# Hi/lo split of the normalised activations taken straight from the PSUM transposes, plus a retuned filler and transpose schedule

A Trainium2 kernel in raw Bass, reviewed for correctness before it was run.

## The reference

~~~python
import jax, jax.numpy as jnp
from jax import lax
import numpy as np
D_MODEL = 1024
BATCH = 1
SEQ = 512
DEPTH = 1
HEAD_DIM = 64
DSA_HEADS = 8
DSA_LATENT = 128
IDX_HEADS = 8
IDX_DIM = 32
DSA_TOPK_MAX = 256
NSA_HEADS = 8
NSA_KV_HEADS = 2
NSA_GROUP = NSA_HEADS // NSA_KV_HEADS
CMP_LEN = 32
CMP_STRIDE = 16
CMP_HIDDEN = 128
SLC_LEN = 64
SLC_TOPN = 16
WINDOW = 512
FORCE_BONUS = 1e6
Q_BLOCK = 128
D_FF = 4 * D_MODEL
RMS_EPS = 1e-6
NEG_INF = -1e30
WIDTH_A = DSA_HEADS * HEAD_DIM
WIDTH_B = NSA_HEADS * HEAD_DIM
NSA_KV_W = NSA_KV_HEADS * HEAD_DIM
COL_SIZES = (WIDTH_A, DSA_LATENT, IDX_HEADS * IDX_DIM, IDX_DIM, IDX_HEADS,
             WIDTH_B, 6 * NSA_KV_W, 3 * NSA_HEADS, 2 * D_MODEL)
D_IN = WIDTH_A + DSA_LATENT + IDX_HEADS * IDX_DIM + IDX_DIM + IDX_HEADS + WIDTH_B + 6 * NSA_KV_W + 3 * NSA_HEADS + 2 * D_MODEL
kernel_name = "hybrid_dsa_nsa_gated_block"
def rms_norm(x, g):
    xf = x.astype(jnp.float32)
    y = xf * lax.rsqrt(jnp.mean(xf * xf, axis=-1, keepdims=True) + RMS_EPS)
    return (y * g.astype(jnp.float32)).astype(x.dtype)
def alibi_slopes(n_heads):
    return jnp.asarray(2.0 ** (-8.0 * np.arange(1, n_heads + 1) / n_heads), dtype=jnp.float32)
def masked_softmax(s, valid):
    p = jax.nn.softmax(jnp.where(valid, s, NEG_INF), axis=-1)
    return jnp.where(valid, p, 0.0)
def split_cols(a, sizes):
    out, start = [], 0
    for n in sizes:
        out.append(a[..., start:start + n])
        start += n
    return out
def to_blocks(a, nb):
    return a.reshape((a.shape[0], nb, Q_BLOCK) + a.shape[2:]).swapaxes(0, 1)
def from_blocks(a):
    a = a.swapaxes(0, 1)
    return a.reshape((a.shape[0], a.shape[1] * a.shape[2]) + a.shape[3:])
def dsa_mixer(q, c_kv, q_idx, k_idx, w_idx, g_q, g_k, g_lat, w_uk, w_uv):
    B, S = q.shape[0], q.shape[1]
    nb = S // Q_BLOCK
    topk = min(DSA_TOPK_MAX, S // 4)
    c = rms_norm(c_kv, g_lat)
    k = rms_norm(c @ w_uk, g_k)
    v = c @ w_uv
    q = rms_norm(q, g_q)
    w_idx = w_idx * (IDX_HEADS ** -0.5 * IDX_DIM ** -0.5)
    slopes = alibi_slopes(DSA_HEADS)
    bi = jnp.arange(B)[:, None, None]
    s_pos = jnp.arange(S)
    def block(args):
        qb, qib, wb, start = args
        t = start + jnp.arange(Q_BLOCK)
        logits = jnp.einsum('bthd,bsd->bths', qib, k_idx).astype(jnp.float32)
        score = jnp.einsum('bths,bth->bts', jax.nn.relu(logits), wb.astype(jnp.float32))
        score = jnp.where((s_pos[None, :] <= t[:, None])[None], score, -jnp.inf)
        _, idx = lax.top_k(score, topk)
        ks = k[bi, idx]
        vs = v[bi, idx]
        dist = (t[None, :, None] - idx).astype(jnp.float32)
        s = jnp.einsum('bthd,btkd->bthk', qb, ks).astype(jnp.float32) * (HEAD_DIM ** -0.5)
        s = s - slopes[None, None, :, None] * dist[:, :, None, :]
        p = masked_softmax(s, (dist >= 0)[:, :, None, :])
        return jnp.einsum('bthk,btkd->bthd', p.astype(vs.dtype), vs)
    starts = jnp.arange(nb, dtype=jnp.int32) * Q_BLOCK
    out = lax.map(block, (to_blocks(q, nb), to_blocks(q_idx, nb), to_blocks(w_idx, nb), starts))
    return from_blocks(out).reshape(B, S, WIDTH_A)
def nsa_mixer(q, kv, gates, g_q, g_kc, g_ks, g_kw, pe_cmp, phi_k1, phi_k2, phi_v1, phi_v2):
    B, S = q.shape[0], q.shape[1]
    KH, G, dh = NSA_KV_HEADS, NSA_GROUP, HEAD_DIM
    nb = S // Q_BLOCK
    scale = dh ** -0.5
    q = rms_norm(q.reshape(B, S, KH, G, dh), g_q)
    k_c, v_c, k_s, v_s, k_w, v_w = [a.reshape(B, S, KH, dh) for a in split_cols(kv, (NSA_KV_W,) * 6)]
    k_s = rms_norm(k_s, g_ks)
    k_w = rms_norm(k_w, g_kw)
    slopes = alibi_slopes(NSA_HEADS).reshape(KH, G)
    pos = jnp.arange(S)
    n_cmp = (S - CMP_LEN) // CMP_STRIDE + 1
    cmp_start = jnp.arange(n_cmp) * CMP_STRIDE
    blk_pos = cmp_start[:, None] + jnp.arange(CMP_LEN)[None, :]
    def compress(a, w1, w2):
        blocks = a[:, blk_pos] + pe_cmp[None, None, :, None, :]
        blocks = blocks.transpose(0, 1, 3, 2, 4).reshape(B, n_cmp, KH, CMP_LEN * dh)
        return jax.nn.gelu(blocks @ w1) @ w2
    kc = rms_norm(compress(k_c, phi_k1, phi_k2), g_kc)
    vc = compress(v_c, phi_v1, phi_v2)
    valid_c = (cmp_start + CMP_LEN - 1)[None, :] <= pos[:, None]
    s_c = jnp.einsum('bsgqd,bcgd->bsgqc', q, kc).astype(jnp.float32) * scale
    p_c = masked_softmax(s_c, valid_c[None, :, None, None, :])
    o_cmp = jnp.einsum('bsgqc,bcgd->bsgqd', p_c.astype(vc.dtype), vc)
    n_slc = S // SLC_LEN
    slc_start = jnp.arange(n_slc) * SLC_LEN
    overlap = ((cmp_start[:, None] < slc_start[None, :] + SLC_LEN)
               & (cmp_start[:, None] + CMP_LEN > slc_start[None, :])).astype(jnp.float32)
    imp = jnp.einsum('bsgqc,cj->bsgj', p_c, overlap)
    cur = pos // SLC_LEN
    blk = jnp.arange(n_slc)
    future = blk[None, :] > cur[:, None]
    forced = (blk[None, :] == 0) | (blk[None, :] == cur[:, None]) | (blk[None, :] == cur[:, None] - 1)
    imp = jnp.where(future[None, :, None, :], -jnp.inf,
                    imp + jnp.where(forced, FORCE_BONUS, 0.0)[None, :, None, :])
    n_top = min(SLC_TOPN, n_slc)
    _, sel = lax.top_k(imp, n_top)
    kb = k_s.reshape(B, n_slc, SLC_LEN, KH, dh).transpose(0, 3, 1, 2, 4)
    vb = v_s.reshape(B, n_slc, SLC_LEN, KH, dh).transpose(0, 3, 1, 2, 4)
    kw_pad = jnp.pad(k_w, ((0, 0), (WINDOW, 0), (0, 0), (0, 0)))
    vw_pad = jnp.pad(v_w, ((0, 0), (WINDOW, 0), (0, 0), (0, 0)))
    bi = jnp.arange(B)[:, None, None, None]
    gi = jnp.arange(KH)[None, None, :, None]
    win_len = WINDOW + Q_BLOCK
    def block(args):
        qb, selb, start = args
        t = start + jnp.arange(Q_BLOCK)
        ks = kb[bi, gi, selb]
        vs = vb[bi, gi, selb]
        kpos = selb[..., None] * SLC_LEN + jnp.arange(SLC_LEN)
        dist = (t[None, :, None, None, None] - kpos).astype(jnp.float32)
        s = jnp.einsum('btgqd,btgnld->btgqnl', qb, ks).astype(jnp.float32) * scale
        s = s - slopes[None, None, :, :, None, None] * dist[:, :, :, None]
        s = s.reshape(B, Q_BLOCK, KH, G, n_top * SLC_LEN)
        valid = (dist >= 0).reshape(B, Q_BLOCK, KH, 1, n_top * SLC_LEN)
        p = masked_softmax(s, valid).reshape(B, Q_BLOCK, KH, G, n_top, SLC_LEN)
        o_slc = jnp.einsum('btgqnl,btgnld->btgqd', p.astype(vs.dtype), vs)
        kw = lax.dynamic_slice_in_dim(kw_pad, start, win_len, axis=1)
        vw = lax.dynamic_slice_in_dim(vw_pad, start, win_len, axis=1)
        wpos = start - WINDOW + jnp.arange(win_len)
        wd = t[:, None] - wpos[None, :]
        wvalid = (wd >= 0) & (wd < WINDOW) & (wpos[None, :] >= 0)
        s_w = jnp.einsum('btgqd,bsgd->btgqs', qb, kw).astype(jnp.float32) * scale
        s_w = s_w - slopes[None, None, :, :, None] * wd.astype(jnp.float32)[None, :, None, None, :]
        p_w = masked_softmax(s_w, wvalid[None, :, None, None, :])
        o_win = jnp.einsum('btgqs,bsgd->btgqd', p_w.astype(vw.dtype), vw)
        return o_slc, o_win
    starts = jnp.arange(nb, dtype=jnp.int32) * Q_BLOCK
    o_slc, o_win = lax.map(block, (to_blocks(q, nb), to_blocks(sel, nb), starts))
    o_slc = from_blocks(o_slc)
    o_win = from_blocks(o_win)
    g = jax.nn.sigmoid(gates.reshape(B, S, KH, G, 3))
    o = g[..., 0:1] * o_cmp + g[..., 1:2] * o_slc + g[..., 2:3] * o_win
    return o.reshape(B, S, WIDTH_B)
def setup_inputs(seed: int = 0) -> dict:
    key = jax.random.key(seed)
    ks = jax.random.split(key, 24)
    f32 = jnp.float32
    L, dh = DEPTH, HEAD_DIM
    def nrm(k, shape, scale):
        return jax.random.normal(k, shape, f32) * scale
    def gain(k, n):
        return 1.0 + 0.05 * jax.random.normal(k, (DEPTH, n), f32)
    return {
        "x": nrm(ks[0], (BATCH, SEQ, D_MODEL), 1.0),
        "g_mix": gain(ks[1], D_MODEL),
        "w_in": nrm(ks[2], (L, D_MODEL, D_IN), D_MODEL ** -0.5),
        "g_q_a": gain(ks[3], dh),
        "g_k_a": gain(ks[4], dh),
        "g_lat_a": gain(ks[5], DSA_LATENT),
        "w_uk_a": nrm(ks[6], (L, DSA_LATENT, dh), DSA_LATENT ** -0.5),
        "w_uv_a": nrm(ks[7], (L, DSA_LATENT, dh), DSA_LATENT ** -0.5),
        "g_q_b": gain(ks[8], dh),
        "g_kc_b": gain(ks[9], dh),
        "g_ks_b": gain(ks[10], dh),
        "g_kw_b": gain(ks[11], dh),
        "pe_cmp_b": nrm(ks[12], (L, CMP_LEN, dh), 0.1),
        "phi_k1_b": nrm(ks[13], (L, CMP_LEN * dh, CMP_HIDDEN), (CMP_LEN * dh) ** -0.5),
        "phi_k2_b": nrm(ks[14], (L, CMP_HIDDEN, dh), CMP_HIDDEN ** -0.5),
        "phi_v1_b": nrm(ks[15], (L, CMP_LEN * dh, CMP_HIDDEN), (CMP_LEN * dh) ** -0.5),
        "phi_v2_b": nrm(ks[16], (L, CMP_HIDDEN, dh), CMP_HIDDEN ** -0.5),
        "w_up_a": nrm(ks[17], (L, WIDTH_A, D_MODEL), WIDTH_A ** -0.5),
        "w_up_b": nrm(ks[18], (L, WIDTH_B, D_MODEL), WIDTH_B ** -0.5),
        "w_out": nrm(ks[19], (L, D_MODEL, D_MODEL), D_MODEL ** -0.5),
        "g_mlp": gain(ks[20], D_MODEL),
        "w_ff1": nrm(ks[21], (L, D_MODEL, D_FF), D_MODEL ** -0.5),
        "w_ff2": nrm(ks[22], (L, D_FF, D_MODEL), D_FF ** -0.5),
    }
def reference(x, g_mix, w_in, g_q_a, g_k_a, g_lat_a, w_uk_a, w_uv_a, g_q_b, g_kc_b, g_ks_b, g_kw_b,
              pe_cmp_b, phi_k1_b, phi_k2_b, phi_v1_b, phi_v2_b, w_up_a, w_up_b, w_out, g_mlp, w_ff1, w_ff2):
    B, S = x.shape[0], x.shape[1]
    for l in range(DEPTH):
        h = rms_norm(x, g_mix[l])
        proj = h @ w_in[l]
        q_a, c_a, qi_a, ki_a, wi_a, q_b, kv_b, gate_b, gate_m = split_cols(proj, COL_SIZES)
        o_a = dsa_mixer(q_a.reshape(B, S, DSA_HEADS, HEAD_DIM), c_a,
                        qi_a.reshape(B, S, IDX_HEADS, IDX_DIM), ki_a, wi_a,
                        g_q_a[l], g_k_a[l], g_lat_a[l], w_uk_a[l], w_uv_a[l])
        o_b = nsa_mixer(q_b, kv_b, gate_b, g_q_b[l], g_kc_b[l], g_ks_b[l], g_kw_b[l],
                        pe_cmp_b[l], phi_k1_b[l], phi_k2_b[l], phi_v1_b[l], phi_v2_b[l])
        gate_a_m, gate_b_m = split_cols(gate_m, (D_MODEL, D_MODEL))
        merged = jax.nn.sigmoid(gate_a_m) * (o_a @ w_up_a[l]) + jax.nn.sigmoid(gate_b_m) * (o_b @ w_up_b[l])
        x = x + merged @ w_out[l]
        h2 = rms_norm(x, g_mlp[l])
        x = x + jnp.square(jax.nn.relu(h2 @ w_ff1[l])) @ w_ff2[l]
    return x
_drawn_inputs = setup_inputs
def setup_inputs(seed=0):
    import zlib
    import numpy as np
    out = dict(_drawn_inputs(seed))
    spreads = {}
    factors = {'g_q_a': 5.941,
     'g_k_a': 7.701,
     'g_lat_a': 3.301,
     'g_q_b': 8.0,
     'g_kc_b': 23.464,
     'g_ks_b': 8.0,
     'g_kw_b': 8.0,
     'pe_cmp_b': 3.113}
    for name, (base, spread) in spreads.items():
        noise = np.random.default_rng([zlib.crc32(name.encode()), seed]).standard_normal(out[name].shape)
        drawn = base * np.exp(spread * noise) if base else spread * noise
        out[name] = __import__('jax').numpy.asarray(drawn.astype(out[name].dtype))
    for name, factor in factors.items():
        out[name] = (out[name] * factor).astype(out[name].dtype)
    return out
~~~

## The kernel before

This version passed the check below.

Parts that the change does not touch are left out, as marked.

~~~python
from contextlib import ExitStack
import concourse.bass as bass
from concourse import mybir
F32 = mybir.dt.float32
F32R = mybir.dt.float32r
ALU = mybir.AluOpType
ACT = mybir.ActivationFunctionType
AX = mybir.AxisListType
P = 128
BANK = 512
SLC_LEN, SLC_TOPN, WINDOW, TOPK_MAX = 64, 16, 512, 256
CMP_LEN, CMP_STRIDE = 32, 16
EPS = 1e-6
MASKED = 1e33
FUTURE = -3.0e38
TAKEN = -3.4e38
FILL = ((2, 2, 2, 2), (2, 2, 2, 2), (1, 1, 1, 2), (2, 2, 2, 2))
SIGMOID_FILL = 10
TAIL = 9
PARTS = 4
GELU_IN, GELU_CUBE = 0.7978845608028654, 0.044715
class Banks:
    def __init__(self):
        self.uses = [0] * 8
        self.at = {}
    def use(self, key, bank):
        self.uses[bank] += 1
        self.at[key] = (bank, self.uses[bank])
    def __getitem__(self, key):
        return self.at[key]
def hybrid_layer(nc, x, g_mix, w_in, g_q_a, g_k_a, g_lat_a, w_uk_a, w_uv_a, g_q_b, g_kc_b, g_ks_b, g_kw_b,
                 pe_cmp_b, phi_k1_b, phi_k2_b, phi_v1_b, phi_v2_b, w_up_a, w_up_b, w_out, g_mlp, w_ff1, w_ff2,
                 out):
    _, S, D = x.shape
    DH = g_q_a.shape[1]
    LAT = g_lat_a.shape[1]
    WA, WB = w_up_a.shape[1], w_up_b.shape[1]
    H = WA // DH
    KH = 2
    G = H // KH
    IH, ID = 8, 32
    FF = w_ff1.shape[2]
    HID = phi_k1_b.shape[2]
    TT = S // P
    KT = D // P
    NCMP = (S - CMP_LEN) // CMP_STRIDE + 1
    CP = NCMP + 1
    TOPK = min(TOPK_MAX, S // 4)
    assert S == BANK and KT == 8 and TT == 4 and H == 8 and DH == 64 and LAT == P and HID == P and CP == 32
    assert min(SLC_TOPN, S // SLC_LEN) == S // SLC_LEN and WINDOW >= S and TOPK == P and WA == WB == 4 * P
    KVW = KH * DH
    Q_A = 0
    IDX = WA
    Q_B = IDX + LAT + IH * ID + ID + IH
    KV = Q_B + WB
    GATE_M = KV + 6 * KVW + 3 * H
    C_IDX, C_KV1, C_QB, C_KV2 = range(4)
    PROJ = [(IDX, Q_B - IDX), (KV, 3 * KVW), (Q_B, WB), (KV + 3 * KVW, 3 * KVW + 3 * H)]
# ... lines 59 to 92 left out
    SLC, WIN, DSA = range(3)
    units = [(br, tt, h) for br in (SLC, WIN, DSA) for tt in range(TT) for h in range(H)]
    NU = len(units)
    T_LAG, PV_LAG = 2, 3
# ... lines 97 to 100 left out
    UP_A_ATOM = min(i for i, (t, _) in enumerate(atoms) if t == tile_at[("up", 0, 0)])
    next_atom = 0
    parts = [(2 * len(PROJ) + 1, i) for i in range(PARTS)]
    def fill(n, until=UP_A_ATOM, now=None):
        nonlocal next_atom
        for _ in range(min(n, until - next_atom)):
# ... lines 107 to 114 left out
            if tiles[t][0] == "qa" and k == tiles[t][4] - 1:
                hf, tt = tiles[t][1:3]
                late.setdefault(now + 1, []).append(("qa_sum", hf, tt))
                late.setdefault(now + 3, []).append(("qa_scale", hf, tt))
                if hf:
                    late.setdefault(now + 4, []).append(("qaT", tt))
            if k == tiles[t][4] - 1 and (t + 1 == len(tiles) or tiles[t + 1][3] != p):
                parts.extend((p + 2, i) for i in range(PARTS))
    SIGMOID_B = 2 * TT * H + 2
    rounds = {tt: list(range(TOPK // 8)) for tt in range(1, TT)}
    late = {2: [("kc",)], 3: [("kw",)], 4: [("gate_b",)], 5: [("kw_dup",)],
            7: [("kcT",), ("kwT", 0)], 8: [("kwT", 1)]}
    for tt in range(TT):
        s0 = (tt + 1) * H + PV_LAG + 2
        for i, kind in enumerate(("cmpS", "cmp_norm", "cmpPT", "cmpO")):
            late.setdefault(s0 + i, []).append((kind, tt))
        late.setdefault(2 * TT * H + PV_LAG + 2 + tt, []).append(("oT", 1, tt))
    for u in range(NU + PV_LAG):
        if u < NU:
            step("qk", u)
        if 0 <= u - T_LAG < NU:
            step("pT", u - T_LAG)
        n = FILL[min(u // (TT * H), 3)][u // H % TT]
        fill(n - 1, now=u)
        for what in late.pop(u, []):
            step(*what)
        if u == SIGMOID_B:
            step("sigmoid", 1)
            fill(SIGMOID_FILL, now=u)
# ... lines 144 to 146 left out
        if parts:
            step("split", *parts.pop(0))
        if u >= PV_LAG:
            step("pv", u - PV_LAG)
            if u - PV_LAG == NU - 1:
                for tt in range(TT - 1):
                    step("oT", 0, tt)
            if u - PV_LAG == NU - 1 or u > PV_LAG and (u - PV_LAG) % H == 0:
                step("close", (u - PV_LAG) // H if u - PV_LAG == NU - 1 else (u - PV_LAG) // H - 1)
    assert not late and not any(rounds.values())
    fill(TAIL)
# ... lines 158 to 163 left out
    START = [("square", 0), ("square", 1), ("scale", 0), ("square", 2), ("T", 0), ("scale", 1), ("T", 1),
             ("square", 3), ("scale", 2), ("split", 0), ("chunk", 0), ("T", 2), ("chunk", 1), ("scale", 3),
             ("T", 3), ("chunk", 2), ("chunk", 3), ("split", 1)]
    RENORM = [("chunk", 0), ("square", 0), ("chunk", 1), ("square", 1), ("scale", 0), ("chunk", 2), ("square", 2),
# ... lines 168 to 182 left out
    INDEX_UNITS = [(tt, h) for tt in range(1, TT) for h in range(IH)]
# ... lines 184 to 248 left out
    with ExitStack() as ctx:
        def sem(name):
            return ctx.enter_context(nc.semaphore(name))
        psum = ctx.enter_context(nc.psum_tensor("psum", [P, 8, BANK], F32))
# ... lines 253 to 258 left out
        K = 1024
# ... lines 260 to 273 left out
        R_GMIX, R_GMLP, R_LAT = 0, KT, 2 * KT
        R_QA, R_KA, R_QB, R_KS, R_KW, R_KC = range(2 * KT + 1, 2 * KT + 7)
        R_PE = 2 * KT + 7
        NG = R_PE + CMP_LEN // 2
# ... lines 278 to 288 left out
        NORMS = {}
        at = 0
        sizes = [("c", TT), ("ks", TT * KH), ("ka", TT)] + [(f"qb{tt}", H) for tt in range(TT)]
        sizes += [("kc", 1), ("kw", TT * KH)] + [(f"qa{hf}{tt}", H // 2) for hf in range(2) for tt in range(TT)]
        for name, n in sizes:
            NORMS[name] = (len(NORMS) + 1, slice(at, at + n))
            at += n
        nss = place_small("nss", [P, at])
# ... lines 297 to 302 left out
        row_inv = place_small("row_inv", [P, 3 * TT * H])
        gate_b = place_small("gate_b", [P, TT, 3 * H])
        cmp_max = place_small("cmp_max", [P, TT * H])
        cmp_sum = place_small("cmp_sum", [P, TT * H])
        kc = place_small("kc", [CP * KH, DH])
        kcT = place_small("kcT", [P, KH * CP])
        hid = place_small("hid", [P, 2, KH, NCMP])
        gel = place_small("gel", [P, 2, KH, NCMP])
        gel_k = place_small("gel_k", [P, KH, CP])
        phi2 = place_small("phi2", [P, 2, DH])
        w_ukv = place_small("w_ukv", [P, 2, DH])
        small = (small + 511) // 512 * 512
        hf = place("hf", [P, 2, BANK], small)
        Z = small + 4 * K
        xs = place("xs", [P, TT, D], Z + 76 * K)
        xt = place("xt", [P, TT, D], Z + 92 * K)
        p_idx = place("p_idx", [P, TT, PROJ[C_IDX][1]], Z)
        p_kv1 = place("p_kv1", [P, TT, PROJ[C_KV1][1]], Z + 7 * K)
        cmp_in = place("cmp_in", [P, 2, 2, KH, S // 2], Z + 16 * K)
        qbT = place("qbT", [P, H // 2, S], Z + 24 * K)
        p_kv2 = place("p_kv2", [P, TT, PROJ[C_KV2][1]], Z + 32 * K)
        gain_rows = place("gain_rows", [R_LAT, P], Z + 39 * K)
        more_rows = place("more_rows", [NG - R_LAT, P], Z + 40 * K)
        p_q = place("p_q", [P, TT, H * DH], Z + 39 * K)
        cmp_dup = place("cmp_dup", [P, 2, TT, KH, 2, DH], Z + 47 * K)
# ... lines 328 to 382 left out
        x_scaled = sem("x_scaled")
        h_hi_done = sem("h_hi_done")
        h_lo_done = sem("h_lo_done")
        norm_squared = sem("norm_squared")
        norm_summed = sem("norm_summed")
# ... lines 388 to 394 left out
        exp_done = sem("exp_done")
        pv_done = sem("pv_done")
        oT_hi_done = sem("oT_hi_done")
        qb_scaled = sem("qb_scaled")
        qa_scaled = sem("qa_scaled")
        sigmoids = sem("sigmoids")
        mixed = sem("mixed")
        cmp_soft_in = sem("cmp_soft_in")
        cmp_exp = sem("cmp_exp")
        cmp_p = sem("cmp_p")
        m_hi_done = sem("m_hi_done")
        m_lo_done = sem("m_lo_done")
        relu_done = sem("relu_done")
        act_done = sem("act_done")
        a_hi_done = sem("a_hi_done")
        a_lo_done = sem("a_lo_done")
        y_done = sem("y_done")
        dve_chain = sem("dve_chain")
        pool_chain = sem("pool_chain")
        act_chain = sem("act_chain")
        def chained(eng, semaphore):
            count = [0]
            def link(ins):
                count[0] += 1
                ins.then_inc(semaphore, 1)
                eng.wait_ge(semaphore, count[0])
            return link
# ... lines 422 to 425 left out
        def wait_drained(eng, key):
            b, n = bank[key]
            eng.wait_ge(bank_drained[b], n)
        def drained(ins, key):
            ins.then_inc(bank_drained[bank[key][0]], 1)
        def wait_released(eng, p):
            kind, what = released[p]
# ... lines 433 to 441 left out
        SPLIT_SIZE = [k * n for _, k, n in panels] + [2048, 2048]
# ... lines 443 to 447 left out
        def drains_probT(u):
            return "vector" if units[u][0] == DSA and u % 2 else "scalar"
        def round_oT(se, copy, m, tt):
            ps = wait_full(se, ("oT", m, tt))
            copy(oT_hi[m][:, :, tt * P:(tt + 1) * P], ps.rearrange("p (k t) -> p k t", k=4)).then_inc(oT_hi_done, 1)
        def weigh(ve, link, tt, ps, factor, key):
            o3 = ps.rearrange("p (h d) -> p h d", d=DH)
# ... lines 455 to 457 left out
        def split_oT(ve, tt_op, m, tt):
            i = tt if m else TT + tt
            ps = wait_full(ve, ("oT", m, tt))
            ve.wait_ge(oT_hi_done, i + 1)
            tok = slice(tt * P, (tt + 1) * P)
# ... lines 463 to 466 left out
        def _(sp):
# ... lines 468 to 499 left out
            for tt in range(TT):
                wait_drained(sp, ("oT", 0, tt))
            sp.dma_start(xt[:, :, :], xv).then_inc(x_reloaded, 16)
            for p in range(OUT0 + 2, FF1):
# ... lines 504 to 580 left out
        CONSTS_ALL = 2 + 1 + 2 * H + 3 + 1
        @block.scalar
        def _(se):
            link = chained(se, act_chain)
            def copy(dst, src, scale=1.0):
                return nc.scalar.activation(dst, src, ACT.Copy, scale=scale)
            def round_panel(p, part=None):
                se.wait_ge(stage_loaded[p % 2], 16 * (p // 2 + 1))
                if p >= 2:
                    wait_released(se, p - 2)
                cols, count = panel_part(p, part)
                copy(w_hi[:, p % 2, cols], stage[:, p % 2, cols]).then_inc(hi_done, count)
            def round_h(key, tt, hfl):
                i = 2 * tt + hfl
                wait_drained(se, (key, tt, hfl))
                copy(hT_hi[:, 4 * hfl:4 * hfl + 4, tt * P:(tt + 1) * P],
                     hf[:, i % 2, :].rearrange("p (k t) -> p k t", k=4)).then_inc(h_hi_done, 1)
            def squares(name, src, dst):
                i, _ = NORMS[name]
                if i >= 2:
                    se.wait_ge(norm_summed, i - 1)
                nc.scalar.activation(dst, src, ACT.Square).then_inc(norm_squared, 1)
            def drain_proj(c, dst):
                for tt in range(TT):
                    ps = wait_full(se, ("proj", c, tt))
                    drained(copy(dst[:, tt, :], ps[:, 0:PROJ[c][1]]), ("proj", c, tt))
            def drain_T(key, dst, gain=None):
                ps = wait_full(se, key)
                scale = 1.0 if gain is None else gains[:, gain:gain + 1]
                drained(copy(dst, ps[:, 0:dst.shape[1]], scale), key)
            for r, src in ((R_GMIX, g_mix), (R_GMLP, g_mlp)):
                se.dma_start(gain_rows[r:r + KT, :], src[0].rearrange("(k p) -> k p", p=P)).then_inc(gains_loaded, 16)
            def square_x(i, tt):
                nc.scalar.activation(xs[:, tt, :], xt[:, tt, :], ACT.Square, accum_out=xss[:, i:i + 1])\
                    .then_inc(x_squared, 1)
            for what, tt in START:
                if what == "square":
                    se.wait_ge(x_loaded[tt], 16)
                    square_x(tt, tt)
                elif what == "T":
                    for hfl in range(2):
                        round_h("hT", tt, hfl)
                elif what == "split":
                    round_panel(tt)
            round_panel(2)
            drain_proj(C_IDX, p_idx)
            for tt in range(TT):
                wait_drained(se, ("proj", C_IDX, tt))
            squares("c", p_idx[:, :, 0:LAT], square[:, 0:TT * LAT].rearrange("p (t n) -> p t n", t=TT))
            ki = p_idx[:, :, LAT + IH * ID:LAT + IH * ID + ID]
            copy(ki_dup[:, :, :, :], ki[:, :, None, :].to_broadcast([P, TT, G, ID])).then_inc(ev["ki_dup"], 1)
            round_panel(3)
            round_panel(4)
            wait_drained(se, "more_gains")
# ... lines 635 to 679 left out
            for kind, *a in script:
# ... lines 681 to 726 left out
                elif kind == "tile":
                    t, k = a
                    what, m, i, _, nk, _ = tiles[t]
                    if k == nk - 1 and what == "gate":
                        ps = wait_full(se, ("tile", t))
                        drained(copy(merge[m][i][:, :], ps), ("tile", t))
                    elif k == nk - 1 and what == "qa":
                        ps = wait_full(se, ("tile", t))
                        q = p_q[:, i, m * 2 * P:(m + 1) * 2 * P]
                        drained(copy(q, ps[:, 0:2 * P]), ("tile", t))
                        wait_drained(se, ("tile", t))
                        squares(f"qa{m}{i}", q, square_late[:, 0:2 * P])
                    elif k == nk - 1 and m == 0:
                        se.wait_ge(mixed, i + 1)
                        copy(mT_hi[:, i, :], merge[0][i][:, :]).then_inc(m_hi_done, 1)
            for p in range(OUT0, FF1 - 1):
                round_panel(p + 2)
            for what, tt in RENORM:
                if what == "square":
                    wait_drained(se, ("out", 1, tt))
                    square_x(TT + tt, tt)
                elif what == "T":
                    for hfl in range(2):
                        round_h("h2T", tt, hfl)
            round_panel(FF1 + 1)
            def up_groups(i):
                for k in range(4):
                    b0 = 4 * (k // 2)
                    if k % 2 == 0:
                        se.wait_ge(half_used, 2 * i + (HALVES_FF1 + 1 + k // 2))
                    else:
                        se.wait_ge(bank_full[b0 + 3], i + ff1_first[b0 + 3])
                    se.wait_ge(stage_loaded[k % 2], 32 * i + 16 * ((FF1 + 2 + k) // 2 + 1))
                    copy(w_hi[:, k % 2, :], stage[:, k % 2, :]).then_inc(hi_done, PARTS)
                    if k % 2:
                        for j in range(4):
                            nc.scalar.activation(act[:, bass.ds(8 * i + (b0 + j), 1), :].rearrange("p a t -> p (a t)"),
                                                 psum[:, b0 + j, :], ACT.Relu).then_inc(bank_drained[b0 + j], 1)
            def round_act(q, pair, count):
                se.wait_ge(act_done, count)
                copy(a_hi[:, q % 2, :], act[:, pair, :].rearrange("p a t -> p (a t)")).then_inc(a_hi_done, 1)
            with se.Fori(0, NFF1 // 4 - 1) as i:
                up_groups(i)
            for q in range(2):
                round_act(q, slice(2 * q, 2 * q + 2), 2 * q + 2)
            up_groups(NFF1 // 4 - 1)
            se.wait_ge(act_done, FF // P)
            with se.Fori(0, NFF2 // 2 - 1) as i:
                for k in range(2):
                    se.wait_ge(ff2_used, 2 * i + (k + 1))
                    se.wait_ge(stage_loaded[k], 16 * i + 16 * ((FF2 + 2 + k) // 2 + 1))
                    copy(w_hi[:, k, :], stage[:, k, :]).then_inc(hi_done, PARTS)
                    copy(a_hi[:, k, :], act[:, bass.ds(4 * i + (4 + 2 * k), 2), :].rearrange("p a t -> p (a t)"))\
                        .then_inc(a_hi_done, 1)
        @block.vector
        def _(ve):
            link = chained(ve, dve_chain)
            tt_op = nc.vector.tensor_tensor
            def split_panel(p, part=None):
                cols, count = panel_part(p, part)
                ve.wait_ge(hi_done, PARTS * (p + 1) if part is None else PARTS * p + part + 1)
                tt_op(w_lo[:, p % 2, cols], stage[:, p % 2, cols], w_hi[:, p % 2, cols].bitcast(F32), ALU.subtract)\
                    .then_inc(split_done, count)
            def scale_x(i, tt):
                ve.wait_ge(x_rstd, i + 1)
                nc.vector.tensor_scalar(xs[:, tt, :], xt[:, tt, :], xrstd[:, i:i + 1], None, ALU.mult)\
                    .then_inc(x_scaled, 1)
            def drain_h(i, tt, key, row):
                for hfl in range(2):
                    j = i + hfl
                    ps = wait_full(ve, (key, tt, hfl))
                    g = gains[:, row + 4 * hfl:row + 4 * hfl + 4]
                    if j >= 2:
                        ve.wait_ge(h_lo_done, j - 1)
                    drained(tt_op(hf[:, j % 2, :].rearrange("p (k t) -> p k t", k=4), ps.rearrange("p (k t) -> p k t", k=4),
                                  g[:, :, None].to_broadcast([P, 4, P]), ALU.mult), (key, tt, hfl))
                for hfl in range(2):
                    j = i + hfl
                    ve.wait_ge(h_hi_done, j + 1)
                    tok = slice(tt * P, (tt + 1) * P)
                    tt_op(hT_lo[:, 4 * hfl:4 * hfl + 4, tok],
                          hf[:, j % 2, :].rearrange("p (k t) -> p k t", k=4),
                          hT_hi[:, 4 * hfl:4 * hfl + 4, tok].bitcast(F32), ALU.subtract).then_inc(h_lo_done, 1)
            def norm_sum(name, n, squared):
                i, cols = NORMS[name]
                rows = squared.shape[0]
                ve.wait_ge(norm_squared, i)
                link(nc.vector.tensor_reduce(nss[0:rows, cols], squared.rearrange("p (a n) -> p a n", n=n),
                                             AX.X, ALU.add))
                nc.vector.tensor_scalar(nvar[0:rows, cols], nss[0:rows, cols], 1.0 / n, EPS, ALU.mult, ALU.add)\
                    .then_inc(norm_summed, 1)
            def rstd_of(name):
                i, cols = NORMS[name]
                ve.wait_ge(norm_rstd, i)
                return nrstd[0:CP * KH if name == "kc" else P, cols]
            def scale_q(name, q, heads):
                r = rstd_of(name)
                link(tt_op(r, r, q_scale[:, heads], ALU.mult))
                q3 = q.rearrange("p (h d) -> p h d", d=DH)
                return tt_op(q3, q3, r[:, :, None].to_broadcast([P, q3.shape[1], DH]), ALU.mult)
            ve.wait_ge(consts, 2)
            b, _ = bank["gains"]
            ps = wait_full(ve, "gains")
            drained(nc.vector.tensor_copy(gains[:, 0:R_LAT], ps[:, 0:R_LAT]), "gains")
            ve.wait_ge(bank_drained[b], 1)
            for what, tt in START:
                if what == "scale":
                    scale_x(tt, tt)
                elif what == "T":
                    drain_h(2 * tt, tt, "hT", R_GMIX)
                elif what == "split":
                    split_panel(tt)
            split_panel(2)
            ps = wait_full(ve, "more_gains")
            drained(nc.vector.tensor_copy(gains[:, R_LAT:NG], ps[:, 0:NG - R_LAT]), "more_gains")
            wait_drained(ve, "more_gains")
            norm_sum("c", LAT, square[:, 0:TT * LAT])
            r = rstd_of("c")
            c = p_idx[:, :, 0:LAT]
            tt_op(c, c, r[:, :, None].to_broadcast([P, TT, LAT]), ALU.mult).then_inc(ev["cn"], 1)
            link(nc.vector.tensor_scalar(wi[:, :, :], p_idx[:, :, LAT + IH * ID + ID:],
                                         float(IH ** -0.5 * ID ** -0.5), None, ALU.mult))
# ... lines 849 to 851 left out
            def scale_dup(name, dst, src):
                r = rstd_of(name)
                r = r.rearrange("p (t g) -> p t g", g=KH)[:, :, :, None].to_broadcast([P, TT, KH, DH])
                src = src.rearrange("p t (g d) -> p t g d", g=KH)
                link(tt_op(dst[:, :, :, 0, :], src, r, ALU.mult))
# ... lines 857 to 861 left out
            for i in range(4):
                t, g = divmod(i, KH)
                ps = wait_full(ve, ("cmpT", i))
                for par in range(2):
                    rows = slice(par * DH, (par + 1) * DH)
                    for v in range(2):
# ... lines 868 to 873 left out
                        else:
                            ins.then_inc(cmp_in_added, 1)
            norm_sum("ka", DH, square[:, 0:TT * DH])
            r = rstd_of("ka")
# ... lines 878 to 881 left out
            for u, (tt, h) in enumerate(INDEX_UNITS):
# ... lines 883 to 887 left out
                else:
                    ve.wait_ge(index_added, u)
                    ins = nc.vector.scalar_tensor_tensor(out=dst, in0=relu[:, u % 2, 0:w], scalar=wi[:, tt, h:h + 1],
                                                         in1=dst, op0=ALU.mult, op1=ALU.add)
                ins.then_inc(index_added, 1)
            split_panel(7)
            for tt in range(TT + 1):
                if tt < TT:
                    norm_sum(f"qb{tt}", DH, square[:, tt * S:(tt + 1) * S])
                if tt:
                    scale_q(f"qb{tt - 1}", p_q[:, tt - 1, :], slice(0, H)).then_inc(qb_scaled, 1)
            split_panel(8)
            for t in range(2):
# ... lines 901 to 911 left out
            tt_op(gel_v[:, :, :, 0:NCMP], gel[:, 1, :, None, :].to_broadcast([P, KH, G, NCMP]),
                  hid[:, 1, :, None, :].to_broadcast([P, KH, G, NCMP]), ALU.mult).then_inc(ev["gelu"], 1)
            def split_merged(i):
                ve.wait_ge(m_hi_done, i + 1)
                tt_op(mT_lo[i][:, :], merge[0][i][:, :], mT_hi[:, i, :].bitcast(F32), ALU.subtract).then_inc(m_lo_done, 1)
            gates = gate_b[:, :, :].rearrange("p t (h b) -> p t h b", b=3)
            cs3 = cmp_sum[:, :].rearrange("p (t h) -> p t h", h=H)
            ve.wait_ge(score_masked, TT - 1)
            for kind, *a in script:
# ... lines 921 to 976 left out
                elif kind == "qa_scale":
                    hf_, tt = a
                    scale_q(f"qa{hf_}{tt}", p_q[:, tt, hf_ * 2 * P:(hf_ + 1) * 2 * P],
                            slice(hf_ * H // 2, (hf_ + 1) * H // 2)).then_inc(qa_scaled, 1)
                elif kind == "cmpS":
                    tt, = a
# ... lines 983 to 991 left out
                    link(nc.vector.tensor_reduce(m, e, AX.X, ALU.max))
                    tt_op(e, e, m[:, :, None].to_broadcast([P, H, CP]), ALU.subtract).then_inc(cmp_soft_in, 1)
                elif kind == "cmp_norm":
                    tt, = a
# ... lines 996 to 1000 left out
                    link(tt_op(cs, cs, gates[:, tt, :, 0], ALU.mult))
                    tt_op(e, e, cmp_valid[:, tt, None, :].to_broadcast([P, H, CP]), ALU.mult).then_inc(cmp_p, 1)
                elif kind == "cmpO":
                    weigh(ve, link, a[0], wait_full(ve, ("cmpO", a[0])), cs3[:, a[0], :], ("cmpO", a[0]))
# ... lines 1005 to 1025 left out
                elif kind == "tile":
# ... lines 1027 to 1029 left out
                    if k == nk - 1 and what == "up":
                        ps = wait_full(ve, ("tile", t))
                        ve.wait_ge(sigmoids, i + 1 if m else KT + i + 1)
                        drained(tt_op(gi, gi, ps, ALU.mult), ("tile", t))
                        wait_drained(ve, ("tile", t))
                        if m == 0:
                            tt_op(gi, gi, merge[1][i][:, :], ALU.add).then_inc(mixed, 1)
                            if i:
                                split_merged(i - 1)
            split_merged(KT - 1)
            split_panel(OUT0 + 2)
            split_panel(OUT0 + 3)
            ve.wait_ge(x_reloaded, 16)
            def add_residual(n, tt):
                ps = wait_full(ve, ("out", n, tt))
                dst = xt[:, tt, n * BANK:(n + 1) * BANK]
                drained(tt_op(dst, dst, ps, ALU.add), ("out", n, tt))
                wait_drained(ve, ("out", n, tt))
            for tt in range(TT):
                add_residual(0, tt)
            split_panel(FF1)
            for what, tt in RENORM:
                if what == "square":
                    add_residual(1, tt)
                elif what == "scale":
                    scale_x(TT + tt, tt)
                elif what == "T":
                    drain_h(2 * TT + 2 * tt, tt, "h2T", R_GMLP)
            split_panel(FF1 + 1)
            def up_groups(i):
                for k in range(4):
                    b0 = 4 * (k // 2)
                    ve.wait_ge(hi_done, 4 * PARTS * i + PARTS * (FF1 + 2 + k + 1))
                    tt_op(w_lo[:, k % 2, :], stage[:, k % 2, :], w_hi[:, k % 2, :].bitcast(F32), ALU.subtract)\
                        .then_inc(split_done, PARTS)
                    if k % 2:
                        for j in range(4):
                            a = act[:, bass.ds(8 * i + (b0 + j), 1), :].rearrange("p a t -> p (a t)")
                            ve.wait_ge(bank_drained[b0 + j], i + ff1_first[b0 + j])
                            tt_op(a, a, a, ALU.mult).then_inc(act_done, 1)
            def split_act(q, pair):
                ve.wait_ge(a_hi_done, q + 1)
                tt_op(a_lo[:, q % 2, :], act[:, pair, :].rearrange("p a t -> p (a t)"),
                      a_hi[:, q % 2, :].bitcast(F32), ALU.subtract).then_inc(a_lo_done, 1)
            with ve.Fori(0, NFF1 // 4 - 1) as i:
                up_groups(i)
            for q in range(2):
                split_act(q, slice(2 * q, 2 * q + 2))
            up_groups(NFF1 // 4 - 1)
            with ve.Fori(0, NFF2 // 2 - 1) as i:
                for k in range(2):
# ... lines 1081 to 1084 left out
                    tt_op(a_lo[:, k, :], act[:, bass.ds(4 * i + (4 + 2 * k), 2), :].rearrange("p a t -> p (a t)"),
                          a_hi[:, k, :].bitcast(F32), ALU.subtract).then_inc(a_lo_done, 1)
            for tt in range(TT):
                for n in range(2):
# ... lines 1089 to 1092 left out
        def _(te):
            mm = nc.tensor.matmul
            def open_bank(key):
# ... lines 1096 to 1098 left out
                return psum[:, b, :]
            def full(ins, key):
                ins.then_inc(bank_full[bank[key][0]], 1)
            def product(dst, a_h, a_l, b_h, b_l, start, stop):
                mm(dst, a_h, b_h, start=start, stop=False)
                mm(dst, a_h, b_l, start=False, stop=False)
                return mm(dst, a_l, b_h, start=False, stop=stop)
            def natural_chunk(p, keys, lhs_hi, lhs_lo, half, tt):
# ... lines 1107 to 1111 left out
                for k in range(4):
                    cols = slice(k * n, (k + 1) * n)
                    last = product(dst, lhs_hi[4 * half + k][:, tok], lhs_lo[4 * half + k][:, tok],
                                   w_hi[:, p % 2, cols], w_lo[:, p % 2, cols],
                                   start=half == 0 and k == 0, stop=half == 1 and k == 3)
# ... lines 1117 to 1125 left out
                full(last, key)
            te.wait_ge(consts, 2)
            te.wait_ge(gains_loaded, 16 * 2)
            transposes("gains", [gain_rows[:, :]])
            hT_k = ([hT_hi[:, k, :] for k in range(KT)], [hT_lo[:, k, :] for k in range(KT)])
            def h_transposes(key, i, tt):
                te.wait_ge(x_scaled, i + 1)
                for hfl in range(2):
                    transposes((key, tt, hfl), [xs[:, tt, (4 * hfl + k) * P:(4 * hfl + k + 1) * P] for k in range(4)])
            def proj(c, half, tts=range(TT)):
                for tt in tts:
                    natural_chunk(2 * c + half, [("proj", c, i) for i in range(TT)], *hT_k, half, tt)
            for what, tt in START:
                if what == "T":
                    h_transposes("hT", tt, tt)
                elif what == "chunk":
                    te.wait_ge(h_lo_done, 2 * tt + 2)
                    proj(C_IDX, 0, (tt,))
            proj(C_IDX, 1)
            te.wait_ge(more_gains_loaded, 16 * 14)
            transposes("more_gains", [more_rows[:, :]])
            proj(C_KV1, 0)
            te.wait_ge(ev["cn"], 1)
            transposes(("T_idx", 0), [p_idx[:, tt, 0:LAT] for tt in range(TT)])
            for i in range(2):
                transposes(("T_idx", 1 + i), [p_idx[:, tt, LAT + i * P:LAT + (i + 1) * P] for tt in range(TT)])
            te.wait_ge(ev["ki_dup"], 1)
            transposes(("T_idx", 3), [ki_dup[:, tt, :, :].rearrange("p r d -> p (r d)") for tt in range(TT)])
            proj(C_KV1, 1)
# ... lines 1155 to 1200 left out
            for kind, *a in script:
                if kind == "qk":
# ... lines 1203 to 1205 left out
                    if h == 0 and br != WIN:
                        wait_drained(te, ("qaT" if br == DSA else "qbT", tt))
                    if s == TT * H:
                        for i in range(KH):
# ... lines 1210 to 1282 left out
                elif kind == "oT":
                    m, tt = a
                    wait_drained(te, ("O", 2 * TT + tt if m == 0 else TT + tt))
                    transposes(("oT", m, tt), [(o_b if m else o_a)[:, tt, k * P:(k + 1) * P] for k in range(4)])
                elif kind == "tile":
                    t, k = a
                    what, m, i, p, nk, c0 = tiles[t]
                    if what == "up" and i == 0 and k == 0:
                        for tt in range(TT):
                            wait_drained(te, ("oT", m, tt))
                    te.wait_ge(split_done, PARTS * (p + 1))
                    dst = open_bank(("tile", t)) if k == 0 else psum[:, bank[("tile", t)][0], :]
                    n = panels[p][2]
                    if what == "qa":
                        tok = slice(i * P, (i + 1) * P)
                        for kk in (2 * k, 2 * k + 1):
                            cols = slice(kk * n, (kk + 1) * n)
                            last = product(dst[:, 0:n], hT_hi[:, kk, tok], hT_lo[:, kk, tok], w_hi[:, p % 2, cols],
                                           w_lo[:, p % 2, cols], start=kk == 0, stop=kk == KT - 1)
                    else:
                        cols = slice(k * n + c0, k * n + c0 + P)
                        b_hi, b_lo = (hT_hi, hT_lo) if what == "gate" else (oT_hi[m], oT_lo[m])
                        last = product(dst, w_hi[:, p % 2, cols], w_lo[:, p % 2, cols], b_hi[:, k, :],
                                       b_lo[:, k, :], start=k == 0, stop=k == nk - 1)
                    if k == nk - 1:
                        full(last, ("tile", t))
            def out_chunk(n, half, tt):
                natural_chunk(OUT0 + 2 * n + half, [("out", n, i) for i in range(TT)],
                              [mT_hi[:, k, :] for k in range(KT)], [mT[:, :] for mT in mT_lo], half, tt)
            for n, half in ((0, 0), (0, 1), (1, 0)):
                if n == 0:
                    te.wait_ge(m_lo_done, 4 * half + 4)
                for tt in range(TT):
                    out_chunk(n, half, tt)
            for what, tt in RENORM:
                if what == "chunk":
                    out_chunk(1, 1, tt)
                elif what == "T":
                    h_transposes("h2T", TT + tt, tt)
            te.wait_ge(h_lo_done, 4 * TT)
            with te.Fori(0, NFF1 // 4) as i:
                for k4 in range(4):
                    gg, half = divmod(k4, 2)
                    te.wait_ge(split_done, 4 * PARTS * i + PARTS * (FF1 + k4 + 1))
                    for j in range(4):
                        b = 4 * gg + j
                        if half == 0:
                            te.wait_ge(bank_drained[b], i + (ff1_first[b] - 1))
                        for k in range(4):
                            cols = slice(k * BANK + j * P, k * BANK + (j + 1) * P)
                            last = product(psum[:, b, :], w_hi[:, half, cols], w_lo[:, half, cols],
                                           hT_hi[:, 4 * half + k, :], hT_lo[:, 4 * half + k, :],
                                           start=half == 0 and k == 0, stop=half == 1 and k == 3)
                        if half:
# ... lines 1337 to 1339 left out
            def down_panel(slot, start, stop):
                for b in range(8):
                    tt, n = divmod(b, 2)
                    dst = open_bank(("y", b)) if start else psum[:, b, :]
                    for k in range(2):
                        tok = slice(k * S + tt * P, k * S + (tt + 1) * P)
                        cols = slice(k * D + n * BANK, k * D + (n + 1) * BANK)
                        last = product(dst, a_hi[:, slot, tok], a_lo[:, slot, tok], w_hi[:, slot, cols],
# ... lines 1348 to 1366 left out
_INS = ['x', 'g_mix', 'w_in', 'g_q_a', 'g_k_a', 'g_lat_a', 'w_uk_a', 'w_uv_a', 'g_q_b', 'g_kc_b', 'g_ks_b',
        'g_kw_b', 'pe_cmp_b', 'phi_k1_b', 'phi_k2_b', 'phi_v1_b', 'phi_v2_b', 'w_up_a', 'w_up_b', 'w_out', 'g_mlp',
        'w_ff1', 'w_ff2']
def kernel(**inputs):
# ... lines 1371 to 1375 left out
    for name in _INS:
        a = np.ascontiguousarray(inputs[name])
        arrays[f"in_{name}"] = a
        args.append(nc.dram_tensor(f"in_{name}", a.shape, mybir.dt.from_np(a.dtype), kind="ExternalInput").ap())
    out = nc.dram_tensor("out_x", inputs["x"].shape, mybir.dt.float32, kind="ExternalOutput").ap()
# ... lines 1381 to 1384 left out
~~~

## The change

The transposed, normalised activations no longer pass through the SBUF buffer `hf`. ScalarE multiplies each 128-column block of the PSUM transpose by its gain and rounds it into `hT_hi`. VectorE then forms `hT_lo` as `ps * gain - hi` in one `scalar_tensor_tensor`, block by block behind ScalarE. The filler counts and the `oT` positions in the DSA phase are retuned, and an unused semaphore is dropped.

~~~diff
--- before.py
+++ after.py
@@ -13,11 +13,11 @@
 EPS = 1e-6
 MASKED = 1e33
 FUTURE = -3.0e38
 TAKEN = -3.4e38
-FILL = ((2, 2, 2, 2), (2, 2, 2, 2), (1, 1, 1, 2), (2, 2, 2, 2))
+FILL = ((2, 2, 2, 2), (2, 2, 2, 2), (1, 1, 1, 1), (2, 2, 2, 2))
 SIGMOID_FILL = 10
-TAIL = 9
+TAIL = 8
 PARTS = 4
 GELU_IN, GELU_CUBE = 0.7978845608028654, 0.044715
 class Banks:
     def __init__(self):
@@ -127,9 +127,9 @@
     for tt in range(TT):
         s0 = (tt + 1) * H + PV_LAG + 2
         for i, kind in enumerate(("cmpS", "cmp_norm", "cmpPT", "cmpO")):
             late.setdefault(s0 + i, []).append((kind, tt))
-        late.setdefault(2 * TT * H + PV_LAG + 2 + tt, []).append(("oT", 1, tt))
+        late.setdefault(2 * TT * H + PV_LAG + 3 + 2 * tt, []).append(("oT", 1, tt))
     for u in range(NU + PV_LAG):
         if u < NU:
             step("qk", u)
         if 0 <= u - T_LAG < NU:
@@ -311,9 +311,8 @@
         gel_k = place_small("gel_k", [P, KH, CP])
         phi2 = place_small("phi2", [P, 2, DH])
         w_ukv = place_small("w_ukv", [P, 2, DH])
         small = (small + 511) // 512 * 512
-        hf = place("hf", [P, 2, BANK], small)
         Z = small + 4 * K
         xs = place("xs", [P, TT, D], Z + 76 * K)
         xt = place("xt", [P, TT, D], Z + 92 * K)
         p_idx = place("p_idx", [P, TT, PROJ[C_IDX][1]], Z)
@@ -403,9 +402,8 @@
         cmp_exp = sem("cmp_exp")
         cmp_p = sem("cmp_p")
         m_hi_done = sem("m_hi_done")
         m_lo_done = sem("m_lo_done")
-        relu_done = sem("relu_done")
         act_done = sem("act_done")
         a_hi_done = sem("a_hi_done")
         a_lo_done = sem("a_lo_done")
         y_done = sem("y_done")
@@ -589,13 +587,14 @@
                 if p >= 2:
                     wait_released(se, p - 2)
                 cols, count = panel_part(p, part)
                 copy(w_hi[:, p % 2, cols], stage[:, p % 2, cols]).then_inc(hi_done, count)
-            def round_h(key, tt, hfl):
-                i = 2 * tt + hfl
-                wait_drained(se, (key, tt, hfl))
-                copy(hT_hi[:, 4 * hfl:4 * hfl + 4, tt * P:(tt + 1) * P],
-                     hf[:, i % 2, :].rearrange("p (k t) -> p k t", k=4)).then_inc(h_hi_done, 1)
+            def round_h(key, tt, hfl, row):
+                ps = wait_full(se, (key, tt, hfl))
+                for j in range(4):
+                    k = 4 * hfl + j
+                    copy(hT_hi[:, k, tt * P:(tt + 1) * P], ps[:, j * P:(j + 1) * P],
+                         gains[:, row + k:row + k + 1]).then_inc(h_hi_done, 1)
             def squares(name, src, dst):
                 i, _ = NORMS[name]
                 if i >= 2:
                     se.wait_ge(norm_summed, i - 1)
@@ -613,14 +612,16 @@
             def square_x(i, tt):
                 nc.scalar.activation(xs[:, tt, :], xt[:, tt, :], ACT.Square, accum_out=xss[:, i:i + 1])\
                     .then_inc(x_squared, 1)
             for what, tt in START:
+                if (what, tt) == ("T", 0):
+                    wait_drained(se, "gains")
                 if what == "square":
                     se.wait_ge(x_loaded[tt], 16)
                     square_x(tt, tt)
                 elif what == "T":
                     for hfl in range(2):
-                        round_h("hT", tt, hfl)
+                        round_h("hT", tt, hfl, R_GMIX)
                 elif what == "split":
                     round_panel(tt)
             round_panel(2)
             drain_proj(C_IDX, p_idx)
@@ -746,9 +747,9 @@
                     wait_drained(se, ("out", 1, tt))
                     square_x(TT + tt, tt)
                 elif what == "T":
                     for hfl in range(2):
-                        round_h("h2T", tt, hfl)
+                        round_h("h2T", tt, hfl, R_GMLP)
             round_panel(FF1 + 1)
             def up_groups(i):
                 for k in range(4):
                     b0 = 4 * (k // 2)
@@ -792,22 +793,21 @@
                 nc.vector.tensor_scalar(xs[:, tt, :], xt[:, tt, :], xrstd[:, i:i + 1], None, ALU.mult)\
                     .then_inc(x_scaled, 1)
             def drain_h(i, tt, key, row):
                 for hfl in range(2):
-                    j = i + hfl
                     ps = wait_full(ve, (key, tt, hfl))
-                    g = gains[:, row + 4 * hfl:row + 4 * hfl + 4]
-                    if j >= 2:
-                        ve.wait_ge(h_lo_done, j - 1)
-                    drained(tt_op(hf[:, j % 2, :].rearrange("p (k t) -> p k t", k=4), ps.rearrange("p (k t) -> p k t", k=4),
-                                  g[:, :, None].to_broadcast([P, 4, P]), ALU.mult), (key, tt, hfl))
-                for hfl in range(2):
-                    j = i + hfl
-                    ve.wait_ge(h_hi_done, j + 1)
-                    tok = slice(tt * P, (tt + 1) * P)
-                    tt_op(hT_lo[:, 4 * hfl:4 * hfl + 4, tok],
-                          hf[:, j % 2, :].rearrange("p (k t) -> p k t", k=4),
-                          hT_hi[:, 4 * hfl:4 * hfl + 4, tok].bitcast(F32), ALU.subtract).then_inc(h_lo_done, 1)
+                    for j in range(4):
+                        k = 4 * hfl + j
+                        hi = hT_hi[:, k, tt * P:(tt + 1) * P].bitcast(F32)
+                        ve.wait_ge(h_hi_done, KT * i + k + 1)
+                        ins = nc.vector.scalar_tensor_tensor(out=hT_lo[:, k, tt * P:(tt + 1) * P],
+                                                             in0=ps[:, j * P:(j + 1) * P],
+                                                             scalar=gains[:, row + k:row + k + 1], in1=hi,
+                                                             op0=ALU.mult, op1=ALU.subtract)
+                        if j == 3:
+                            drained(ins, (key, tt, hfl))
+                        else:
+                            ins.then_inc(h_lo_done, 1)
             def norm_sum(name, n, squared):
                 i, cols = NORMS[name]
                 rows = squared.shape[0]
                 ve.wait_ge(norm_squared, i)
@@ -832,9 +832,9 @@
             for what, tt in START:
                 if what == "scale":
                     scale_x(tt, tt)
                 elif what == "T":
-                    drain_h(2 * tt, tt, "hT", R_GMIX)
+                    drain_h(tt, tt, "hT", R_GMIX)
                 elif what == "split":
                     split_panel(tt)
             split_panel(2)
             ps = wait_full(ve, "more_gains")
@@ -1053,9 +1053,9 @@
                     add_residual(1, tt)
                 elif what == "scale":
                     scale_x(TT + tt, tt)
                 elif what == "T":
-                    drain_h(2 * TT + 2 * tt, tt, "h2T", R_GMLP)
+                    drain_h(TT + tt, tt, "h2T", R_GMLP)
             split_panel(FF1 + 1)
             def up_groups(i):
                 for k in range(4):
                     b0 = 4 * (k // 2)
@@ -1134,13 +1134,17 @@
                     transposes((key, tt, hfl), [xs[:, tt, (4 * hfl + k) * P:(4 * hfl + k + 1) * P] for k in range(4)])
             def proj(c, half, tts=range(TT)):
                 for tt in tts:
                     natural_chunk(2 * c + half, [("proj", c, i) for i in range(TT)], *hT_k, half, tt)
+            def wait_hT(key, i, tt):
+                te.wait_ge(h_lo_done, (KT - 2) * (i + 1))
+                for hfl in range(2):
+                    wait_drained(te, (key, tt, hfl))
             for what, tt in START:
                 if what == "T":
                     h_transposes("hT", tt, tt)
                 elif what == "chunk":
-                    te.wait_ge(h_lo_done, 2 * tt + 2)
+                    wait_hT("hT", tt, tt)
                     proj(C_IDX, 0, (tt,))
             proj(C_IDX, 1)
             te.wait_ge(more_gains_loaded, 16 * 14)
             transposes("more_gains", [more_rows[:, :]])
@@ -1318,9 +1322,10 @@
                 if what == "chunk":
                     out_chunk(1, 1, tt)
                 elif what == "T":
                     h_transposes("h2T", TT + tt, tt)
-            te.wait_ge(h_lo_done, 4 * TT)
+            for tt in range(TT):
+                wait_hT("h2T", TT + tt, tt)
             with te.Fori(0, NFF1 // 4) as i:
                 for k4 in range(4):
                     gg, half = divmod(k4, 2)
                     te.wait_ge(split_done, 4 * PARTS * i + PARTS * (FF1 + k4 + 1))
~~~

## The check

The check is the build for the chip, then a run in the instruction-level simulator with its race detector on. The run must end, and the outputs must be finite and agree with the reference within bounds. The ways it can end:

A. it passes
B. a data race: two accesses to the same memory (SBUF, PSUM or DRAM) that nothing orders, a PSUM bank conflict among them
C. a semaphore race: a wait that different increments can meet, or an increment or clear that is not ordered with a wait and can change what the wait sees
D. deadlock or hang: instructions wait on each other for ever, whether the build finds the cycle, the simulator stops, or the run times out
E. NaN or inf turns up in an output or on the way
F. wrong values: finite, but they differ from the reference by more than the check allows
G. a read of memory that was never written or still holds another tile's data, or an access out of bounds
H. the build refuses the kernel: no space, an operand or instruction that the hardware rules do not allow, or a check of the builder such as low-precision accumulation
I. the chip stops the program with an error

## The review, before the run

**Shared PSUM bank, the place of least trust.** PE fills bank `("hT", tt, hfl)`, and both ScalarE and VectorE now read it.
- VectorE's block j waits for `h_hi_done >= KT*i + k + 1`, so it follows ScalarE's block j.
- ScalarE's block j+1 waits for nothing from VectorE. ACT reading columns 128–255 and DVE reading columns 0–127 of one bank are therefore unordered.
- Nothing is written, so no bytes race. The Trainium skill's PSUM page, however, counts two engines reading the same bank and quadrant as a collision.
- The older `round_oT`/`split_oT` pair also has both engines reading one bank, but there the ScalarE read covers the whole bank and finishes first.
- If the detector treats two reads as a bank conflict, this code fails there. If it needs a write, the code is clean.

**Bank release.** `drained` sits on VectorE's j == 3, which waits for ScalarE's fourth block. All four ACT reads are therefore covered before PE reopens the bank. DVE's j = 0..2 reads rest on in-order completion, or on `wait_hT` where PE has passed it. In START, T2 follows chunk 0 and T3 follows chunk 1, each after the matching `wait_hT`. RENORM waits only at its end, and its bank map is not shown.

**Semaphore counts.**
- `h_hi_done` gains 8 per token tile, and VectorE waits for 8i + k + 1 with i = 0..7. The callers now pass `tt` and `TT + tt`. Consistent.
- `h_lo_done` gains 3 per half, so 6 per tile. PE waits for 6(i+1), that is 6..24 in START and 30..48 before FF1, then for both halves' drains. All eight blocks are covered.
- Each of these two counters has one incrementing engine. `bank_drained` keeps one increment per use.

**Gains.** Rows 0–15 (`0:R_LAT`) hold both `R_GMIX` and `R_GMLP`. ScalarE adds `wait_drained(se, "gains")` before T0. Safe.

**Overwriting hT in RENORM.** ScalarE waits for PE's `h2T` full, which comes after every earlier PE read of `hT_hi`. VectorE's `hT_lo` write follows both. Safe.

**Deadlock in START.** ScalarE T0 needs only PE T0. VectorE T0 follows it, then scale 1, then PE T1, then ScalarE T1. `round_panel(0)`, `split_panel(0)` and chunk 0 come after. No cycle.

**Schedule.**
- `oT(1, tt)` moves to steps 70, 72, 74 and 76, inside the 99 steps, with the `oT_hi_done` order kept. The last WIN tile closes at step 67.
- This assumes one further filler in the omitted lines and that the qa and gate tiles come first, then up-B, then up-A. Fillers then reach 128 atoms after step 63 and about 160 near step 85.
- The up-B tiles, which wait for all four `oT(1)` drains, thus start after step 76.
- The loop ends near 176 atoms instead of 184, and `TAIL` takes it to 184. Eight up-B atoms now fall into the closing lines, which are not shown. They must emit the up-A panel splits before those panels' tiles, or ScalarE would stop at `mixed`. A loop that pops parts as it goes is safe, but this is only partly verified.

**Operands.** `Copy` with an AP scale from PSUM is already used by `drain_T`. `scalar_tensor_tensor` with a `[P,1]` scalar is already used for the index sum. It has one PSUM tensor input, and the SBUF operands start at partition 0. Legal.

**Numerics.** hi is the rounded fp32 product, and lo is the same product minus hi. The mathematics is unchanged.

**Memory.** `hf` goes and `Z` does not move, so the aliases among the other tensors are unchanged. No visible use of `hf` or `relu_done` remains.

The only substantial suspicion is the concurrent reads of one bank. No bytes conflict, and the waits around them are complete. The coordinated retuning also suggests a version that has been run.

Chances: A 53%, B 34%, C 2%, D 6%, E 0.5%, F 2%, G 1%, H 1%, I 0.5%.
Forecast: A.

## The result

The version failed with a data race.

~~~text
PsumBankConflict: PSUM bank conflict (core 0): DVE READ(psum) and the earlier Activation READ(psum) both use PSUM bank 0, partitions 0-31, and nothing orders them: the earlier instruction is Activation instruction #9 and engine DVE is only synchronized with Activation instructions through #6. Two engines may not access one 2048-byte PSUM bank within the same 32-partition quadrant at the same time, reads included and whether or not their bytes overlap (here partitions 0-127 on Activation and 0-127 on DVE): the bank is one single-ported RAM per partition and the hardware does not arbitrate. On trn2 the NEFF runs to completion and NRT reports TRAINIUM_NC_ERROR_TYPE_PSUM_COLLISION (NRT_EXEC_COMPLETED_WITH_ERR, code 1004), a colliding read can return corrupted data and a colliding Activation or DVE write is mostly dropped; measured for every pairing of a PE write, an Activation read or write and a DVE read or write in one block, clean across quadrants and across banks. Order the two with a semaphore wait, or put them on different banks. (neuron-cc's scheduler fences such pairs, in a pass concourse does not run; Tile serializes the accesses to each PSUM bank.)
Prior Instruction I-443 : ACT Activation out=[dt.float32r@hT_hi_52_set+1536:[[4096, 128], [1, 128]]] in=[dt.float32@psum_set+384:[[4096, 128], [1, 128]], 0, dt.float32@gains_55_set+3:[[39, 128], [1, 1]], 0] func=ActivationFunctionType.Copy  update:S[h_hi_done]++1
Current Instruction I-1688 : DVE TensorScalarPtr wait:S[h_hi_done]>=1 out=[dt.float32r@hT_lo_53_set:[[4096, 128], [1, 128]]] in=[dt.float32@psum_set:[[4096, 128], [1, 128]], dt.float32@gains_55_set:[[39, 128], [1, 1]], dt.float32@hT_hi_52_set:[[4096, 128], [1, 128]]] op0=AluOpType.mult reverse0=False op1=AluOpType.subtract reverse1=False apply_transpose=False is_tensor_scalar_addr=False is_scalar_tensor_tensor=True is_tensor_tensor_scan=False negate_second_output=False  update:S[h_lo_done]++1
~~~

## The repair

A later version passed the same check. Against the failing version:

~~~diff
--- before.py
+++ after.py
@@ -789,22 +789,22 @@
                 tt_op(w_lo[:, p % 2, cols], stage[:, p % 2, cols], w_hi[:, p % 2, cols].bitcast(F32), ALU.subtract)\
                     .then_inc(split_done, count)
             def scale_x(i, tt):
                 ve.wait_ge(x_rstd, i + 1)
                 nc.vector.tensor_scalar(xs[:, tt, :], xt[:, tt, :], xrstd[:, i:i + 1], None, ALU.mult)\
                     .then_inc(x_scaled, 1)
             def drain_h(i, tt, key, row):
                 for hfl in range(2):
                     ps = wait_full(ve, (key, tt, hfl))
+                    ve.wait_ge(h_hi_done, KT * i + 4 * hfl + 4)
                     for j in range(4):
                         k = 4 * hfl + j
                         hi = hT_hi[:, k, tt * P:(tt + 1) * P].bitcast(F32)
-                        ve.wait_ge(h_hi_done, KT * i + k + 1)
                         ins = nc.vector.scalar_tensor_tensor(out=hT_lo[:, k, tt * P:(tt + 1) * P],
                                                              in0=ps[:, j * P:(j + 1) * P],
                                                              scalar=gains[:, row + k:row + k + 1], in1=hi,
                                                              op0=ALU.mult, op1=ALU.subtract)
                         if j == 3:
                             drained(ins, (key, tt, hfl))
                         else:
                             ins.then_inc(h_lo_done, 1)
             def norm_sum(name, n, squared):
~~~

## Which parts matter

Each of these was run through the same check:

- only the part of the repair at lines 798 to 798 (from `for j in range(4):`) of the failing version: passed the check
- only the part of the repair at lines 801 to 801 (from `ve.wait_ge(h_hi_done, KT * i + k + 1)`) of the failing version: read memory that it had not written, or went out of bounds ("RuntimeError: Attempt to read data for sbuf tensor hT_hi_52 (id: 9) accessed memory that's uninitialized")

## Why

**The lines.** In `round_h`, ScalarE reads one PSUM bank in four pieces, `ps[:, j * P:(j + 1) * P]`, and each piece increments `h_hi_done` by one. In `drain_h`, VectorE reads the same bank in the same four pieces, each behind `ve.wait_ge(h_hi_done, KT * i + k + 1)`. That wait orders VectorE's block j after ScalarE's block j and after nothing later. ScalarE waits for nothing from VectorE between its blocks, because its only wait is `wait_full` at the top.

Before the change only VectorE read these transposes from the bank. ScalarE took its copy from `hf` in SBUF, after `wait_drained(se, (key, tt, hfl))`. Removing `hf` is what made the bank a shared one.

**The message, decoded.**
- The DVE instruction has `wait:S[h_hi_done]>=1`, input `psum_set` at offset 0 and output `hT_lo` at offset 0. With KT = 8, the wait value 8·i + k + 1 equals 1 only for i = 0 and k = 0. This is block 0 of the first half of token tile 0.
- The Activation instruction reads `psum_set+384`, which is 3·128, so j = 3. It writes `hT_hi+1536`, which is 3·512, so k = 3, and takes its scale from `gains` at +3, which is `R_GMIX + 3`.
- ScalarE's four blocks k = 0..3 are therefore its instructions #6 to #9. The wait for 1 synchronises VectorE through #6, and #9 lies three blocks further on.

Both instructions use bank 0 on partitions 0-127, and nothing orders them. The bytes differ (columns 0–127 and 384–511) and both are reads, but the rule is per bank and quadrant. By the code, the same pattern stands in every half of every tile, for `hT` and for `h2T`. In each half, blocks 1, 2 and 3 of ScalarE are unordered with VectorE's block 0, blocks 2 and 3 with its block 1, and block 3 with its block 2.

**The repair.** The effective line is the added `ve.wait_ge(h_hi_done, KT * i + 4 * hfl + 4)` before `for j in range(4):`. It holds VectorE until ScalarE's fourth block of the half has completed, so all of ScalarE's reads of that use of the bank come first. ScalarE reads the next contents of a bank only after `wait_full`. VectorE releases the bank with `drained(ins, (key, tt, hfl))` on its last block, for PE to fill again. This is a real ordering and does not just quiet the tool. Run alone, this part passed.

Deleting `ve.wait_ge(h_hi_done, KT * i + k + 1)` is tidying. With the new wait in place the counter already holds 8·i + 4·hfl + 4, which is at least 8·i + k + 1 for every k of the half. Run alone, the deletion failed with an uninitialised read of `hT_hi`. The old wait was what put ScalarE's write of `hi` before VectorE's read of it, and without it either engine may start as soon as the bank is full.

**No part in the fault.** `FILL`, `TAIL`, the `oT` steps, `wait_hT`, the new `i` arguments and the removal of `relu_done` stay as they are in the version that passed.

**Not settled.** Why the tool names #9 rather than #7 or #8 is not shown. Whether the deletion alone would also have met the bank conflict is not shown, since that run stopped at the read. What the repair costs in overlap between the two engines was not run.

## On a chip

It can do harm whenever the two engines' reads overlap in time, which the code permits on all four quadrants: the Trainium skill's PSUM page reports that ScalarE reads paired with VectorE reads of one bank and quadrant raised PSUM_COLLISION on 20 of 20 executes, even at disjoint columns, with status 1004 and mostly wrong data for the colliding readers. How often the overlap would occur in this kernel was not run on a chip.

## The review in hindsight

The review named the cause under its first heading: "ACT reading columns 128–255 and DVE reading columns 0–127 of one bank are therefore unordered." It then gave B 34% and forecast A.

The step that went wrong is "If the detector treats two reads as a bank conflict, this code fails there. If it needs a write, the code is clean." That left as an open question a rule the review had just cited from the PSUM page, which counts reads against reads, at disjoint columns too. The closing phrase "the waits around them are complete" was true for the bytes of `hT_hi` and for the bank's filling and release, but no wait ordered ScalarE's later reads of the bank against VectorE's.

The review's own comparison should have decided it. In `split_oT`, `ve.wait_ge(oT_hi_done, i + 1)` follows a single ScalarE copy of the whole bank. In the new code one increment stands for a quarter of the bank, so the wait for k + 1 leaves up to three ScalarE reads free to run beside VectorE. Counting 1 against 4 for the first half shows this without a run.

"The coordinated retuning also suggests a version that has been run" was no evidence about the bank. The other findings agree with the runs: with only the added wait, the version passed with its counts, gains, `wait_hT` and schedule unchanged.

## What to carry to other kernels

When a change makes a second engine read a PSUM bank, check the order of whole-bank use, not only of columns: two reads by different engines in one bank and quadrant need a semaphore between them. When one instruction is split into several that each increment the same semaphore, recompute every wait, because "piece j is done" no longer means "that engine has left the bank". Before deleting a wait, find every dependency it carries: here the per-block wait also ordered the write of `hT_hi` before its read.
